# Start-up order of the first weight unit, and explicit waits for constants, decayed operands and reused value banks

A Trainium2 kernel in raw Bass, reviewed for correctness before it was run.

## The reference

~~~python
import jax, jax.numpy as jnp
from jax import lax
import numpy as np
D_MODEL = 2048
BATCH = 1
SEQ = 256
DEPTH = 2
N_A_LAYERS = DEPTH // 2
N_B_LAYERS = DEPTH - N_A_LAYERS
EXPAND = 2
D_INNER = EXPAND * D_MODEL
HG_KEY_DIM = 128
HG_HEADS = D_MODEL // HG_KEY_DIM
HG_KEY_TOTAL = HG_HEADS * HG_KEY_DIM
HG_VAL_DIM = D_INNER // HG_HEADS
HG_CHUNK = 64
MLA_HEADS = 32
Q_LORA = 768
KV_LORA = 512
NOPE_DIM = 128
ROPE_DIM = 64
V_DIM = 128
ATTN_BLOCK = 128
ROPE_THETA = 10000.0
EPS = 1e-6
kernel_name = "yoco_hgrn2_mla_hybrid"
def rmsnorm(x, g):
    xf = x.astype(jnp.float32)
    y = xf * lax.rsqrt(jnp.mean(xf * xf, axis=-1, keepdims=True) + EPS)
    return (y * g.astype(jnp.float32)).astype(x.dtype)
def rope_tables(seq):
    pos = jnp.arange(seq, dtype=jnp.float32)
    inv_freq = ROPE_THETA ** (-jnp.arange(0, ROPE_DIM, 2, dtype=jnp.float32) / ROPE_DIM)
    ang = pos[:, None] * inv_freq[None, :]
    return jnp.cos(ang), jnp.sin(ang)
def apply_rope(x, cos, sin):
    xf = x.astype(jnp.float32)
    x1, x2 = jnp.split(xf, 2, axis=-1)
    out = jnp.concatenate([x1 * cos - x2 * sin, x2 * cos + x1 * sin], axis=-1)
    return out.astype(x.dtype)
def hgrn2_mixer(h, w_in, g_norm, w_out, lb):
    B, S, _ = h.shape
    proj = h @ w_in
    q, f, i, g = jnp.split(proj, [HG_KEY_TOTAL, 2 * HG_KEY_TOTAL, 2 * HG_KEY_TOTAL + D_INNER], axis=-1)
    ff = f.astype(jnp.float32)
    lb = lb.astype(jnp.float32)
    log_f = jnp.log(lb + (1.0 - lb) * jax.nn.sigmoid(ff))
    k = (1.0 - lb) * jax.nn.sigmoid(-ff)
    nc = S // HG_CHUNK
    def to_chunks(t, d):
        return t.astype(jnp.float32).reshape(B, nc, HG_CHUNK, HG_HEADS, d).transpose(1, 0, 3, 2, 4)
    qc, kc, gc = to_chunks(q, HG_KEY_DIM), to_chunks(k, HG_KEY_DIM), to_chunks(log_f, HG_KEY_DIM)
    vc = to_chunks(i, HG_VAL_DIM)
    causal = jnp.tril(jnp.ones((HG_CHUNK, HG_CHUNK), dtype=bool))
    def step(state, inp):
        q_, k_, v_, g_ = inp
        b = jnp.cumsum(g_, axis=2)
        o_inter = jnp.einsum('bhck,bhkv->bhcv', q_ * jnp.exp(b), state)
        rel = b[:, :, :, None, :] - b[:, :, None, :, :]
        decay = jnp.exp(jnp.where(causal[None, None, :, :, None], rel, -jnp.inf))
        scores = jnp.einsum('bhtk,bhsk,bhtsk->bhts', q_, k_, decay)
        o_intra = jnp.einsum('bhts,bhsv->bhtv', scores, v_)
        b_last = b[:, :, -1:, :]
        new_state = jnp.exp(b_last[:, :, 0, :])[..., None] * state + \
            jnp.einsum('bhsk,bhsv->bhkv', k_ * jnp.exp(b_last - b), v_)
        return new_state, o_inter + o_intra
    state0 = jnp.zeros((B, HG_HEADS, HG_KEY_DIM, HG_VAL_DIM), jnp.float32)
    _, o = lax.scan(step, state0, (qc, kc, vc, gc))
    o = o.transpose(1, 0, 3, 2, 4).reshape(B, S, HG_HEADS, HG_VAL_DIM).astype(h.dtype)
    o = rmsnorm(o, g_norm).reshape(B, S, D_INNER)
    return (o * jax.nn.silu(g)) @ w_out
def shared_mla_kv(stream, kv_in_norm_g, w_kv_down, kv_norm_g, w_kv_up, cos, sin):
    B, S, _ = stream.shape
    ckv = rmsnorm(stream, kv_in_norm_g) @ w_kv_down
    c, k_rope = jnp.split(ckv, [KV_LORA], axis=-1)
    kv = (rmsnorm(c, kv_norm_g) @ w_kv_up).reshape(B, S, MLA_HEADS, NOPE_DIM + V_DIM)
    k_nope, v = jnp.split(kv, [NOPE_DIM], axis=-1)
    k_rope = apply_rope(k_rope, cos, sin)
    return k_nope, k_rope, v
def causal_mla_attention(q_nope, q_rope, k_nope, k_rope, v):
    B, S, H, _ = q_nope.shape
    nb = S // ATTN_BLOCK
    scale = (NOPE_DIM + ROPE_DIM) ** -0.5
    key_pos = jnp.arange(S)
    def to_blocks(t):
        return t.reshape(B, nb, ATTN_BLOCK, *t.shape[2:]).swapaxes(0, 1)
    def one_block(args):
        qn, qr, start = args
        s = jnp.einsum('bqhd,bkhd->bhqk', qn, k_nope) + jnp.einsum('bqhr,bkr->bhqk', qr, k_rope)
        s = s.astype(jnp.float32) * scale
        q_pos = start + jnp.arange(ATTN_BLOCK)
        s = jnp.where(key_pos[None, :] <= q_pos[:, None], s, -jnp.inf)
        p = jax.nn.softmax(s, axis=-1).astype(v.dtype)
        return jnp.einsum('bhqk,bkhd->bqhd', p, v)
    starts = jnp.arange(nb, dtype=jnp.int32) * ATTN_BLOCK
    out = lax.map(one_block, (to_blocks(q_nope), to_blocks(q_rope), starts))
    return out.swapaxes(0, 1).reshape(B, S, H, V_DIM)
def mla_query_mixer(h, w_in, q_norm_g, w_q_up, w_out, k_nope, k_rope, v, cos, sin):
    B, S, _ = h.shape
    cq, gate = jnp.split(h @ w_in, [Q_LORA], axis=-1)
    q = (rmsnorm(cq, q_norm_g) @ w_q_up).reshape(B, S, MLA_HEADS, NOPE_DIM + ROPE_DIM)
    q_nope, q_rope = jnp.split(q, [NOPE_DIM], axis=-1)
    q_rope = apply_rope(q_rope, cos[:, None, :], sin[:, None, :])
    attn = causal_mla_attention(q_nope, q_rope, k_nope, k_rope, v).reshape(B, S, D_INNER)
    return (attn * jax.nn.silu(gate)) @ w_out
def setup_inputs(seed: int = 0) -> dict:
    key = jax.random.key(seed)
    ks = jax.random.split(key, 20)
    def w(k, shape, fan_in):
        return jax.random.normal(k, shape, jnp.float32) * fan_in ** -0.5
    def gain(k, shape):
        return 1.0 + 0.02 * jax.random.normal(k, shape, jnp.float32)
    hg_in_cols = 2 * HG_KEY_TOTAL + 2 * D_INNER
    return {
        "x": jax.random.normal(ks[0], (BATCH, SEQ, D_MODEL), jnp.float32),
        "norm_g": gain(ks[1], (DEPTH, D_MODEL)),
        "hg_w_in": w(ks[2], (N_A_LAYERS, D_MODEL, hg_in_cols), D_MODEL),
        "hg_g_norm": gain(ks[3], (N_A_LAYERS, HG_VAL_DIM)),
        "hg_w_out": w(ks[4], (N_A_LAYERS, D_INNER, D_MODEL), D_INNER),
        "hg_lb": 0.5 * jax.random.normal(ks[5], (DEPTH, HG_KEY_TOTAL), jnp.float32),
        "kv_in_norm_g": gain(ks[6], (D_MODEL,)),
        "w_kv_down": w(ks[7], (D_MODEL, KV_LORA + ROPE_DIM), D_MODEL),
        "kv_norm_g": gain(ks[8], (KV_LORA,)),
        "w_kv_up": w(ks[9], (KV_LORA, MLA_HEADS * (NOPE_DIM + V_DIM)), KV_LORA),
        "mla_w_in": w(ks[10], (N_B_LAYERS, D_MODEL, Q_LORA + D_INNER), D_MODEL),
        "mla_q_norm_g": gain(ks[11], (N_B_LAYERS, Q_LORA)),
        "mla_w_q_up": w(ks[12], (N_B_LAYERS, Q_LORA, MLA_HEADS * (NOPE_DIM + ROPE_DIM)), Q_LORA),
        "mla_w_out": w(ks[13], (N_B_LAYERS, D_INNER, D_MODEL), D_INNER),
        "final_norm_g": gain(ks[14], (D_MODEL,)),
    }
def reference(x, norm_g, hg_w_in, hg_g_norm, hg_w_out, hg_lb, kv_in_norm_g, w_kv_down, kv_norm_g,
              w_kv_up, mla_w_in, mla_q_norm_g, mla_w_q_up, mla_w_out, final_norm_g):
    S = x.shape[1]
    cos, sin = rope_tables(S)
    lower_bounds = jnp.cumsum(jax.nn.softmax(hg_lb.astype(jnp.float32), axis=0), axis=0)
    h = x
    k_nope = k_rope = v = None
    for layer in range(DEPTH):
        if layer < N_A_LAYERS:
            h = h + hgrn2_mixer(rmsnorm(h, norm_g[layer]), hg_w_in[layer], hg_g_norm[layer],
                                hg_w_out[layer], lower_bounds[layer])
        else:
            j = layer - N_A_LAYERS
            if j == 0:
                k_nope, k_rope, v = shared_mla_kv(h, kv_in_norm_g, w_kv_down, kv_norm_g, w_kv_up, cos, sin)
            h = h + mla_query_mixer(rmsnorm(h, norm_g[layer]), mla_w_in[j], mla_q_norm_g[j],
                                    mla_w_q_up[j], mla_w_out[j], k_nope, k_rope, v, cos, sin)
    return rmsnorm(h, final_norm_g)
_drawn_inputs = setup_inputs
def setup_inputs(seed=0):
    import zlib
    import numpy as np
    out = dict(_drawn_inputs(seed))
    spreads = {}
    factors = {'hg_g_norm': 5.983,
     'kv_in_norm_g': 8.0,
     'kv_norm_g': 8.0,
     'mla_q_norm_g': 8.0,
     'final_norm_g': 2.785}
    for name, (base, spread) in spreads.items():
        noise = np.random.default_rng([zlib.crc32(name.encode()), seed]).standard_normal(out[name].shape)
        drawn = base * np.exp(spread * noise) if base else spread * noise
        out[name] = __import__('jax').numpy.asarray(drawn.astype(out[name].dtype))
    for name, factor in factors.items():
        out[name] = (out[name] * factor).astype(out[name].dtype)
    return out
~~~

## The kernel before

This version passed the check below.

Parts that the change does not touch are left out, as marked.

~~~python
import concourse.bass as bass
from concourse import mybir
from contextlib import ExitStack
TOKENS = 256
TILES = TOKENS // 128
D_MODEL = 2048
D_INNER = 4096
KEY_DIM = 128
HG_HEADS = 16
HG_VAL = 256
MLA_HEADS = 32
Q_LORA = 768
KV_LORA = 512
NOPE = 128
ROPE = 64
V_DIM = 128
EPS = 1e-6
ATT_SCALE = float(NOPE + ROPE) ** -0.5
MASKED = -1e30
SMALLEST_F = 1e-19
KT = D_MODEL // 128
KT_INNER = D_INNER // 128
KT_Q = Q_LORA // 128
KT_C = KV_LORA // 128
UNIT = 1024
UNIT_Q = 1152
RING = 4
AHEAD = 3
STEPS = 8
A_UNITS = 24
B_UNITS = 16
GROUPS = D_MODEL // 512
O_UNITS = KT_INNER // 2
KV_UNITS = 8
CQ_UNITS = 12
ROPE_UNITS = 2
C_UNITS = KV_UNITS + CQ_UNITS + ROPE_UNITS
A0 = 0
WO0 = A0 + STEPS * A_UNITS
KV0 = WO0 + GROUPS * O_UNITS
B0 = KV0 + C_UNITS
OUT0 = B0 + STEPS * B_UNITS
UNITS = OUT0 + GROUPS * O_UNITS
LEVELS = 8
LEVELS_AT = 9
SCORES_AT = (18, 19)
OUT_AT = 22
CONST_COLS = 128 + 128 + 256 + 256 + 384
LEVEL_COLS = (LEVELS - 1) * 128
MASK_COLS = LEVEL_COLS + 2 * 128
PAIR = 2 * TOKENS
GAIN_COLS = 3 * KT + KT_C + KT_Q + 2 + 2 * HG_HEADS
def build(nc, w_a, w_o, w_c, w_bkv, w_bq, w_bg, w_out, x, consts, masks, gains, final_g, out, h_store):
    fp32 = mybir.dt.float32
    f32r = mybir.dt.float32r
    ALU = mybir.AluOpType
    ACT = mybir.ActivationFunctionType
    AX = mybir.AxisListType
    ds = bass.ds
    ctx = ExitStack()
    with ctx:
        def sb(name, shape, dt=fp32, stack=ctx):
            return stack.enter_context(nc.sbuf_tensor(name, shape, dt))
        def sem(name):
            return ctx.enter_context(nc.semaphore(name))
# ... lines 66 to 100 left out
        h_flat = h[:, :, :].rearrange("p t n -> p (t n)")
        qk_dec = h_flat.rearrange("p (l e r t) -> p l e r t", l=LEVELS, e=2, r=2)
        mask_sb = sb("mask_sb", [128, MASK_COLS], stack=a_mem)
        lb_tmp = sb("lb_tmp", [128, 3, HG_HEADS], stack=a_mem)
        lb = sb("lb", [128, HG_HEADS], stack=a_mem)
        one_lb = sb("one_lb", [128, HG_HEADS], stack=a_mem)
        kq = sb("kq", [128, 2 * PAIR], stack=a_mem)
        ranges = sb("ranges", [128, 2 * PAIR], stack=a_mem)
        levels_mem = ExitStack()
        level_scores = sb("level_scores", [128, LEVEL_COLS], stack=levels_mem)
        levels_mem.close()
        att_lo = sb("att_lo", [128, 2, TILES, 128], f32r, stack=a_mem)
        cross_lo = sb("cross_lo", [128, 2, 128], f32r, stack=a_mem)
        sb("levels_rest", [128, LEVEL_COLS - (2 * TILES + 2) * 128], stack=a_mem)
        both_tiles = sb("both_tiles", [128, 2, 128], stack=a_mem)
        att = ranges[:, 0:512].rearrange("p (e t n) -> p e t n", e=2, t=TILES)
        cross_own = sb("cross_own", [128, 2 * 128 + 2 * TILES], stack=a_mem)
        att_hi = sb("att_hi", [128, 2, TILES, 128], f32r, stack=a_mem)
        cross_hi = sb("cross_hi", [128, 2, 128], f32r, stack=a_mem)
        own = cross_own[:, 256:256 + 2 * TILES]
        val_hi = sb("val_hi", [128, TILES, 512], f32r, stack=a_mem)
        val_lo = sb("val_lo", [128, TILES, 512], f32r, stack=a_mem)
        gate = sb("gate", [128, TILES, 512], stack=a_mem)
        a_mem.close()
        b_mem = ExitStack()
        cT_hi = sb("cT_hi", [128, KT_C, TOKENS], f32r, stack=b_mem)
        cT_lo = sb("cT_lo", [128, KT_C, TOKENS], f32r, stack=b_mem)
        cqT_hi = sb("cqT_hi", [128, KT_Q, TOKENS], f32r, stack=b_mem)
        cqT_lo = sb("cqT_lo", [128, KT_Q, TOKENS], f32r, stack=b_mem)
        k_nope = sb("k_nope", [128, 4, TOKENS], stack=b_mem)
        q_nope = sb("q_nope", [128, 4, TOKENS], stack=b_mem)
        q_rope = sb("q_rope", [128, 2, TOKENS], stack=b_mem)
        rot_sb = sb("rot_sb", [128, 2, TOKENS], stack=b_mem)
        k_even = sb("k_even", [128, TOKENS], stack=b_mem)
        k_odd = sb("k_odd", [128, TOKENS], stack=b_mem)
        v_sb = sb("v_sb", [128, TILES, 512], stack=b_mem)
        prob = sb("prob", [128, 2, 384], stack=b_mem)
# ... lines 138 to 150 left out
        ps = ctx.enter_context(nc.psum_tensor("ps", [128, 8 * 512], fp32))
# ... lines 152 to 157 left out
        gain_ready = sem("gain_ready")
        const_ready = sem("const_ready")
        x_again = [sem(f"x_again{g}") for g in range(GROUPS)]
        h_stored = sem("h_stored")
# ... lines 162 to 183 left out
        logf_ready = sem("logf_ready")
        q_ready = sem("q_ready")
        k_ready = sem("k_ready")
        behind_clear = sem("behind_clear")
# ... lines 188 to 195 left out
        parted = sem("parted")
        cross_ready = sem("cross_ready")
        score_done = sem("score_done")
        att_ready = sem("att_ready")
        val_ready = sem("val_ready")
        vlo_ready = sem("vlo_ready")
        own_added = sem("own_added")
        att_rounded = sem("att_rounded")
# ... lines 204 to 261 left out
        def b_cols(n):
            return UNIT_Q if 4 <= n % B_UNITS < 8 else UNIT
        def half(ap, level, i):
            return ap.rearrange("p e (b i m) -> p e b i m", i=2, m=1 << level)[:, :, :, i, :]
# ... lines 266 to 280 left out
        def unit_gains(unit):
# ... lines 282 to 292 left out
            else:
                return None
            width = UNIT // rows
            return [(gain[:, kt + e:kt + e + 1], slice(e * width, (e + 1) * width)) for e in range(rows)]
        def unit_number(base, i, per, n):
            return base + i * per + n if known(i) else base + n
        def x_bank(pair):
            return 2 + pair % 6
        @block.sync
        def _(sp):
            x_rows = x.rearrange("(t p) n -> p t n", p=128)
            def load_x(g, done, cols=slice(0, 512)):
                cols = slice(g * 512 + cols.start, g * 512 + cols.stop)
                sp.dma_start(h[:, :, cols], x_rows[:, :, cols]).then_inc(done, 16)
            def load(unit, s, src, cols):
                if not known(unit) or unit >= RING:
                    sp.wait_ge(lo_ready, unit - (RING - 1))
                sp.dma_start(w_raw[:, s, 0:cols], src).then_inc(raw_ready[s], 16)
            sp.dma_start(ident, consts[:, 0:128]).then_inc(ident_ready, 16)
            load_x(0, x_first, slice(0, 256))
            sp.dma_start(gain_sb[:, :], gains).then_inc(gain_ready, 16)
            load(0, 0, w_a[0], UNIT)
            load_x(0, x_ready[0], slice(256, 512))
            for n in range(1, GROUPS):
                load_x(n, x_ready[n])
                load(n, n, w_a[n], UNIT)
            for n in range(RING, 2 * RING):
                load(n, n - RING, w_a[n], UNIT)
            sp.dma_start(const_sb[:, 128:], consts[:, 128:]).then_inc(const_ready, 16)
            sp.dma_start(mask_sb[:, :], masks).then_inc(const_ready, 16)
            with sp.Fori(2, STEPS * A_UNITS // RING) as i:
                for n in range(RING):
                    load(i * RING + n, n, w_a[i * RING + n], UNIT)
            for n in range(RING):
                load(WO0 + n, slot(WO0, n), w_o[n], UNIT)
            sp.wait_ge(cross_done, STEPS)
            def store_stream(g):
                sp.wait_ge(h_ready, TILES * (g + 1))
                cols = slice(g * 512, (g + 1) * 512)
                sp.dma_start(h_store.rearrange("(t p) n -> p t n", p=128)[:, :, cols], h[:, :, cols]).then_inc(h_stored, 16)
            for i in range(1, GROUPS * O_UNITS // RING):
# ... lines 334 to 337 left out
                for n in range(RING):
                    load(WO0 + i * RING + n, n, w_o[i * RING + n], UNIT)
            for n in range(C_UNITS):
                load(KV0 + n, slot(KV0, n), w_c[n], UNIT)
                if n == RING:
                    store_stream(GROUPS - 1)
            with sp.Fori(0, STEPS) as j:
                for n in range(B_UNITS):
                    src = w_bkv[j * 4 + n] if n < 4 else w_bq[j * 4 + (n - 4)] if n < 8 else w_bg[j * 8 + (n - 8)]
                    load(j * B_UNITS + (B0 + n), slot(B0, n), src, b_cols(n))
            for n in range(2 * RING):
                load(OUT0 + n, slot(OUT0, n), w_out[n], UNIT)
            sp.wait_ge(yb_lo, STEPS)
            sp.wait_ge(h_stored, 16 * GROUPS)
            for i in range(2, GROUPS * O_UNITS // RING):
# ... lines 353 to 357 left out
                for n in range(RING):
                    load(OUT0 + i * RING + n, slot(OUT0, n), w_out[i * RING + n], UNIT)
            for part in range(TILES * GROUPS):
                tile, g = divmod(part, GROUPS)
# ... lines 362 to 408 left out
        def _(act):
            def split_hi(base, i, per, n, cols=UNIT):
                s = slot(base, n)
                turn = (base + n - s) // RING + 1
# ... lines 413 to 422 left out
                    act.activation(ms[:, t:t + 1], src[:, t:t + 1], ACT.Copy, scale=r_h2[:, square, t:t + 1],
                                   bias=EPS).then_inc(done, 1)
            def x_hi(pair):
                act.wait_ge(turned, pair + 1)
                for e in range(2):
                    kt = 2 * pair + e
                    act.activation(nT_hi[:, kt, :], bank(x_bank(pair))[:, e * TOKENS:(e + 1) * TOKENS], ACT.Copy,
                                   scale=g_hg[:, kt:kt + 1]).then_inc(n_hi, 1)
            def x_squares(g):
                if g == 0:
                    act.wait_ge(x_first, 16)
                act.wait_ge(x_ready[g], 16)
                for t in range(TILES):
                    if g:
                        act.wait_ge(sq_done, TILES * g + t - 1)
                    act.activation((kq, level_scores)[t][:, 0:512], h[:, t, g * 512:(g + 1) * 512], ACT.Square,
                                   accum_out=sums[:, 8 + 4 * t + g:9 + 4 * t + g]).then_inc(sq_done, 1)
            act.wait_ge(gain_ready, 16)
            x_hi(0)
            split_hi(A0, 0, A_UNITS, 0)
            x_hi(1)
            for n in range(1, AHEAD):
                split_hi(A0, 0, A_UNITS, n)
            def y_out(jp):
                def gate_sigmoid():
                    act.wait_ge(unit_done, jp * A_UNITS + A_UNITS)
                    for t in range(TILES):
                        last = act.activation(gate[:, t, :], bank(4 + t), ACT.Sigmoid, scale=r_x[:, t:t + 1])
                    last.then_inc(gsig_ready, 1)
                def turned_hi():
                    act.wait_ge(yturn_done, jp + 1)
                    for c in range(4):
                        last = act.activation(aT_hi[:, ds(jp * 4 + c, 1), :], ps[:, 4 * 512 + c * 256:4 * 512 + (c + 1) * 256],
                                              ACT.Copy, scale=g_o[:, c % 2:c % 2 + 1])
                    last.then_inc(y_hi, 1)
                return gate_sigmoid, turned_hi
            def a_step(j, first):
                if not first:
                    gate_sigmoid, turned_hi = y_out(j - 1)
                for n in range(A_UNITS):
                    split_hi(A0, j, A_UNITS, n + AHEAD)
                    if first and n + 2 < KT // 2:
                        x_hi(n + 2)
# ... lines 466 to 502 left out
                    if n == 17:
                        act.wait_ge(unit_done, j * A_UNITS + 16)
                        for t in range(TILES):
                            last = act.activation(val_hi[:, t, :], bank(2 + t), ACT.Copy, scale=r_x[:, t:t + 1])
                        last.then_inc(val_ready, 1)
                    if n == SCORES_AT[1]:
                        act.wait_ge(own_added, j + 1)
                        act.activation(att_hi[:, :, :, :], att[:, :, :, :], ACT.Copy)
                        act.activation(cross_hi[:, :, :].rearrange("p e n -> p (e n)"), cross_own[:, 0:256],
                                       ACT.Copy).then_inc(att_rounded, 1)
                    if n == OUT_AT:
# ... lines 514 to 534 left out
            for g in range(GROUPS):
                for n in range(O_UNITS):
                    split_hi(WO0, g, O_UNITS, n + AHEAD)
                    if g == 0 and n == 0:
                        gate_sigmoid()
# ... lines 540 to 545 left out
            for n in range(C_UNITS):
                split_hi(KV0, 0, 0, n + AHEAD)
                if n == 0:
                    h_squares(GROUPS - 1, h, GROUPS)
# ... lines 550 to 587 left out
            def b_step(j, first):
                if not first:
                    gate_sigmoid, turned_hi = yb_out(j - 1)
                for n in range(B_UNITS):
                    split_hi(B0, j, B_UNITS, n + AHEAD, b_cols(n + AHEAD))
                    if n == 0 and not first:
                        gate_sigmoid()
# ... lines 595 to 625 left out
            for g in range(GROUPS):
                for n in range(O_UNITS):
                    if g * O_UNITS + n + AHEAD < GROUPS * O_UNITS:
                        split_hi(OUT0, g, O_UNITS, n + AHEAD)
                    if g == 0 and n == 0:
                        gate_sigmoid()
# ... lines 632 to 639 left out
        def _(dve):
            def split_lo(base, i, per, n, cols=UNIT):
                s = slot(base, n)
                dve.wait_ge(hi_ready, i * per + (base + n + 1))
# ... lines 644 to 671 left out
            def factor_diagonal(r, norm):
                dve.wait_ge(norm_ready, norm)
                for t in range(TILES):
                    last = dve.tensor_scalar(diag[:, t * 128:(t + 1) * 128], ident, r[:, t:t + 1], None, ALU.mult)
                last.then_inc(diag_ready, 1)
            def take_factor(b, norm):
                dve.wait_ge(factor_done, norm)
                dve.tensor_copy(row_factor[:, :], bank(b)[:, 0:TOKENS]).then_inc(factor_ready, 1)
                dve.wait_ge(factor_ready, norm)
            def by_factor(dst, src, heads):
                return dve.tensor_tensor(dst.rearrange("p (i t) -> p i t", i=heads), src.rearrange("p (i t) -> p i t", i=heads),
                                         row_factor[:, None, :].to_broadcast([128, heads, TOKENS]), ALU.mult)
            def stream_sum(squares_done, squares, done):
                dve.wait_ge(squares_done, squares)
                dve.tensor_reduce(h_sums[:, :], sums[:, 8:16].rearrange("p (t g) -> p t g", t=TILES), AX.X,
                                  ALU.add).then_inc(h_sum, 1)
            dve.memset(ones[:, :], 1.0)
            dve.wait_ge(gain_ready, 16)
            x_lo(0)
            split_lo(A0, 0, A_UNITS, 0)
            x_lo(1)
            for n in range(1, AHEAD):
                split_lo(A0, 0, A_UNITS, n)
            def y_out(jp):
                def gated():
                    dve.wait_ge(gsig_ready, jp + 1)
                    for t in range(TILES):
                        last = dve.scalar_tensor_tensor(out=gate[:, t, :], in0=bank(4 + t), scalar=r_x[:, t:t + 1],
                                                        in1=gate[:, t, :], op0=ALU.mult, op1=ALU.mult)
                    last.then_inc(silu_ready, 1)
                    dve.wait_ge(silu_ready, jp + 1)
                    dve.wait_ge(o_norm, jp + 1)
                    for t in range(TILES):
                        for e in range(2):
                            cols = gate[:, t, e * HG_VAL:(e + 1) * HG_VAL]
                            i = 2 * t + e
                            last = dve.scalar_tensor_tensor(
                                out=cols, in0=ps[:, 6 * 512 + i * HG_VAL:6 * 512 + (i + 1) * HG_VAL],
                                scalar=rnorm[:, i:i + 1], in1=cols, op0=ALU.mult, op1=ALU.mult)
                    last.then_inc(y_ready, 1)
                def turned_lo():
                    dve.wait_ge(y_hi, jp + 1)
                    for c in range(4):
                        last = lo_part(dve, aT_lo[:, ds(jp * 4 + c, 1), :], ps[:, 4 * 512 + c * 256:4 * 512 + (c + 1) * 256],
                                       g_o[:, c % 2:c % 2 + 1], aT_hi[:, ds(jp * 4 + c, 1), :])
                    last.then_inc(y_lo, 1)
                return gated, turned_lo
            def a_step(j, first):
                def decayed(level):
                    dve.wait_ge(decay_ready, j * LEVELS + (level + 1))
                    if level == 0:
                        dve.wait_ge(k_ready, j + 1)
                    for into, tokens in places(level, kq):
                        last = dve.tensor_tensor(into, into, tokens, ALU.mult)
                    last.then_inc(qk_ready, 1)
                def take_scores(head):
                    base = (6, 0)[head] * 512
                    dve.wait_ge(score_done, j * 2 + (head + 1))
                    if head or not first:
                        dve.wait_ge(summed, j * 2 + head)
                    dve.tensor_tensor(level_scores[:, :], ps[:, base:base + LEVEL_COLS], mask_sb[:, 0:LEVEL_COLS],
                                      ALU.mult).then_inc(masked_ready, 1)
                    dve.wait_ge(masked_ready, j * 2 + (head + 1))
                    dve.tensor_reduce(both_tiles[:, head, :], level_scores[:, :].rearrange("p (l t) -> p t l", l=LEVELS - 1),
                                      AX.X, ALU.add).then_inc(summed, 1)
                    dve.wait_ge(summed, j * 2 + (head + 1))
                    dve.tensor_tensor(att[:, head, :, :], both_tiles[:, head, None, :].to_broadcast([128, TILES, 128]),
                                      mask_sb[:, LEVEL_COLS:].rearrange("p (t n) -> p t n", t=TILES),
                                      ALU.mult).then_inc(parted, 1)
                def add_own():
                    dve.wait_ge(cross_done, j + 1)
                    dve.tensor_copy(cross_own[:, :], bank(2)[:, 0:256 + 2 * TILES]).then_inc(cross_ready, 1)
                    dve.wait_ge(cross_ready, j + 1)
                    dve.wait_ge(parted, j * 2 + 2)
                    for head in range(2):
                        for tile in range(TILES):
                            i = TILES * head + tile
                            scores = att[:, head, tile, :]
                            last = dve.scalar_tensor_tensor(out=scores, in0=ident, scalar=own[:, i:i + 1], in1=scores,
                                                            op0=ALU.mult, op1=ALU.add)
                    last.then_inc(own_added, 1)
                    dve.wait_ge(att_rounded, j + 1)
                    for lo, whole, high in ((att_lo[:, :, :, :], att[:, :, :, :], att_hi[:, :, :, :]),
                                            (cross_lo[:, :, :], cross_own[:, 0:256].rearrange("p (e n) -> p e n", e=2), cross_hi[:, :, :])):
                        last = dve.tensor_tensor(lo, whole, high.bitcast(fp32), ALU.subtract)
                    last.then_inc(att_ready, 1)
                if not first:
                    gated, turned_lo = y_out(j - 1)
                for n in range(A_UNITS):
                    split_lo(A0, j, A_UNITS, n + AHEAD)
                    if first and n + 2 < KT // 2:
                        x_lo(n + 2)
                    if first and n == 2:
                        layer_logits()
                    if first and n == 4:
                        lower_bounds()
                    if first and n == 5:
                        stream_sum(sq_done, TILES * GROUPS, 1)
                    if first and n == 6:
                        factor_diagonal(r_x, 1)
                    if n == 0 and not first:
# ... lines 773 to 775 left out
                    if n == 7:
                        dve.wait_ge(unit_done, j * A_UNITS + 8)
                        if first:
                            take_factor(6, 1)
                        for mem, b, done in ((ranges, 1, f_ready), (kq, 0, q_ready)):
                            dve.tensor_tensor(q_side(mem), bank(b).rearrange("p (e t n) -> p e t n", e=2, t=TILES),
                                              row_factor[:, :].rearrange("p (t n) -> p t n", t=TILES)[:, None]
                                              .to_broadcast([128, 2, TILES, 128]), ALU.mult).then_inc(done, 1)
                    if n == 8:
                        dve.wait_ge(sig_ready, j * 2 + 2)
                        dve.tensor_scalar(q_side(ranges), q_side(ranges), SMALLEST_F, None, ALU.max).then_inc(sig_clamped, 1)
                        if first:
                            dve.wait_ge(lb_step, 7)
                        for e in range(2):
                            head = kq[:, :].rearrange("p (c e r n) -> p e r c n", c=2, e=2, r=2)[:, e, 0]
                            last = dve.tensor_scalar(head, head, one_lb[:, ds(j * 2 + e, 1)], None, ALU.mult)
                        last.then_inc(k_ready, 1)
                    if LEVELS_AT <= n < LEVELS_AT + LEVELS:
                        decayed(n - LEVELS_AT)
                    if n == LEVELS_AT + LEVELS:
                        dve.wait_ge(qk_ready, j * LEVELS + LEVELS)
                        for tile in range(TILES):
                            k_mem = tile_side(kq, tile, 0)
                            last = dve.tensor_tensor(k_mem, k_mem, tile_side(kq, tile, 1), ALU.mult)
                        last.then_inc(own_ready, 1)
                    if n in SCORES_AT:
                        take_scores(SCORES_AT.index(n))
                    if n == 17:
                        dve.wait_ge(val_ready, j + 1)
                        for t in range(TILES):
                            last = lo_part(dve, val_lo[:, t, :], bank(2 + t), r_x[:, t:t + 1], val_hi[:, t, :])
                        last.then_inc(vlo_ready, 1)
                    if n == SCORES_AT[1]:
                        add_own()
            a_step(0, True)
            with dve.Fori(1, STEPS) as j:
                a_step(j, False)
            def residual(g, stream, loaded, banks, done):
                dve.wait_ge(loaded, 16)
                dve.wait_ge(unit_done, done)
                for t in range(TILES):
                    cols = stream[:, t, g * 512:(g + 1) * 512]
                    dve.tensor_tensor(cols, bank(banks + t), cols, ALU.add).then_inc(h_ready, 1)
            def turned_stream_lo(g):
# ... lines 820 to 824 left out
            for g in range(GROUPS):
                for n in range(O_UNITS):
                    split_lo(WO0, g, O_UNITS, n + AHEAD)
                    if g == 0 and n == 0:
                        gated()
# ... lines 830 to 835 left out
            for n in range(C_UNITS):
                split_lo(KV0, 0, 0, n + AHEAD)
                if n == 0:
                    residual(GROUPS - 1, h, x_again[GROUPS - 1], 2 * ((GROUPS - 1) % 2), KV0)
# ... lines 840 to 900 left out
            def b_step(j, first):
# ... lines 902 to 916 left out
                for n in range(B_UNITS):
                    split_lo(B0, j, B_UNITS, n + AHEAD, b_cols(n + AHEAD))
                    if n == 0 and not first:
                        gated()
# ... lines 921 to 956 left out
            for g in range(GROUPS):
                for n in range(O_UNITS):
                    if g * O_UNITS + n + AHEAD < GROUPS * O_UNITS:
                        split_lo(OUT0, g, O_UNITS, n + AHEAD)
                    if g == 0 and n == 0:
                        gated()
# ... lines 963 to 977 left out
        def _(pe):
# ... lines 979 to 1036 left out
            def a_step(j, first):
# ... lines 1038 to 1044 left out
                def cross_and_own():
                    pe.wait_ge(vlo_ready, j + 1)
                    pe.wait_ge(own_ready, j + 1)
                    for head in range(2):
# ... lines 1049 to 1055 left out
                for n in range(A_UNITS):
                    u = n % 8
                    kts = (2 * u, 2 * u + 1)
                    if n < 8:
                        if first:
                            pe.wait_ge(n_lo, 2 * u + 2)
                        elif n == 0:
                            pe.wait_ge(o_sq, j)
                        parts = [(4 * e + m, kts[e], m * TOKENS, u == 0 and e == 0 and m % 2 == 0, u == 7 and e == 1)
                                 for e in range(2) for m in range(4)]
                        turned_out(A0, j, A_UNITS, n, nT, parts)
                        if first and n + 2 < KT // 2:
                            turn_x(n + 2)
                        if first and n == 7:
                            factor_rows(6, 1)
                    elif n < 16:
                        if n == 8 and not first:
                            pe.wait_ge(val_ready, j)
                        natural(A0, j, A_UNITS, n, nT, kts, 512, (2, 3), u == 0, u == 7)
                    else:
                        if n == 16 and not first:
                            pe.wait_ge(y_lo, j)
                        natural(A0, j, A_UNITS, n, nT, kts, 512, (4, 5), u == 0, u == 7)
                    if n == 2 and not first:
                        pe.wait_ge(y_ready, j)
                        turn_y(gate, 4, yturn_done)
                    if n in SCORES_AT:
                        scores(SCORES_AT.index(n))
                    if n == SCORES_AT[1]:
                        cross_and_own()
                    if n == OUT_AT:
                        pe.wait_ge(att_ready, j + 1)
                        for e in range(2):
                            v = slice(e * HG_VAL, (e + 1) * HG_VAL)
                            at0, at1, cross = ([hi, lo] for hi, lo in ((att_hi[:, e, 0, :], att_lo[:, e, 0, :]),
                                                                      (att_hi[:, e, 1, :], att_lo[:, e, 1, :]),
                                                                      (cross_hi[:, e, :], cross_lo[:, e, :])))
                            for b, pairs in ((6, ((at0, 0),)), (7, ((cross, 0), (at1, 1)))):
                                for k, (a, t) in enumerate(pairs):
# ... lines 1095 to 1103 left out
                    for n in range(O_UNITS):
                        if g == 0 and n == 0:
                            extra(0)
                        if g == 1 and n == 0:
                            extra(1)
                        if g >= 2 and n == 0:
                            pe.wait_ge(h_ready, TILES * (h_before + g - 1))
                        if g == 0 and n == O_UNITS - 2:
                            pe.wait_ge(y_count, STEPS)
                        b = 2 * (g % 2)
                        natural(base, g, O_UNITS, n, aT, (2 * n, 2 * n + 1), 512, (b, b + 1), n == 0, n == O_UNITS - 1)
                        if n == 2:
                            turn(g)
            def wo_banks(g):
                if g == 0:
                    pe.wait_ge(o_sq, STEPS)
                else:
                    pe.wait_ge(val_ready, STEPS)
            def wo_turn(g):
                if g == 0:
                    pe.wait_ge(y_ready, STEPS)
                    turn_y(gate, 4, yturn_done)
                else:
                    turn_stream(g - 1)
            project(WO0, 0, y_lo, wo_banks, wo_turn)
            def rotated(dst, src):
                return pe.matmul(dst, rotate, src, start=True, stop=True)
            for n in range(C_UNITS):
                if n < 8:
                    if n == 0:
                        pe.wait_ge(h_ready, TILES * 3)
                    pe.wait_ge(stream_lo, n // 2 + 1)
                    natural(KV0, 0, 0, n, nT, (2 * n, 2 * n + 1), 512, (0, 1), n == 0, n == 7)
                elif n < KV_UNITS + 8:
                    u = n - KV_UNITS
# ... lines 1139 to 1161 left out
            def b_step(j, first):
# ... lines 1163 to 1190 left out
                for n in range(B_UNITS):
# ... lines 1192 to 1212 left out
                        for place in range(9):
                            kt, m = divmod((n - 4) * 9 + place, 6)
                            at = (4 * 512 + m * TOKENS) if m < 4 else (m - 4) * TOKENS
                            parts.append((place, kt, at, kt == 0 and m % 2 == 0, kt == KT_Q - 1))
                        turned_out(B0, j, B_UNITS, n, cqT, parts)
                    else:
                        if n == 8:
                            pe.wait_ge(v_ready, j + 1)
                        u = n - 8
                        natural(B0, j, B_UNITS, n, nT, (2 * u, 2 * u + 1), 512, (2, 3), u == 0, u == 7)
                    if n == 0 and first:
                        pe.wait_ge(c_scaled, 6)
                        for kt in range(KT_Q):
                            for t in range(TILES):
                                at = 4 * 512 + kt * TOKENS + t * 128
                                mm = pe.transpose(ps[:, at:at + 128], cq_nat[t][:, kt * 128:(kt + 1) * 128], ident)
                        mm.then_inc(c_turned, 1)
                        pe.wait_ge(kr_raw, 1)
                        rotated(bank(7)[:, 256:512], rot_sb[:, 0, :]).then_inc(kr_rot, 1)
                    if n == 2 and not first:
                        pe.wait_ge(yb_ready, j)
                        turn_y(gate_b, 6, ybturn_done)
                    if n == 8:
                        pe.wait_ge(qr_raw, j + 1)
                        rotated(bank(1), q_rope[:, :, :].rearrange("p i t -> p (i t)")).then_inc(qr_rot, 1)
                    if n == 10:
                        pe.wait_ge(qn_ready, j + 1)
                        pe.wait_ge(qr_step, j * 3 + 3)
                        if first:
                            pe.wait_ge(kr_step, 6)
                        head_scores(0)
                    if n == 12:
                        turn_probs(0)
                        if not first:
                            pe.wait_ge(yb_lo, j)
# ... lines 1248 to 1273 left out
def constants():
# ... lines 1275 to 1282 left out
    ang = np.tile((pos[:, None] * freq[None, :]).astype(np.float32)[token_order()].T, (4, 1))
# ... lines 1284 to 1294 left out
def kernel(x, norm_g, hg_w_in, hg_g_norm, hg_w_out, hg_lb, kv_in_norm_g, w_kv_down, kv_norm_g,
# ... lines 1296 to 1308 left out
    parts = [qf, w_in[:, 2 * key:2 * key + D_INNER], w_in[:, 2 * key + D_INNER:]]
    w_a = np.stack([units(p, 2, 512) for p in parts], axis=1).reshape(STEPS * A_UNITS, 128, UNIT)
    w_o = units(a["w_o"][0], 2, 512).reshape(-1, 128, UNIT)
    rope2 = np.concatenate([a["kv"][:, KV_LORA:]] * 2, axis=1)
    mw = a["mw"][0]
    w_c = np.concatenate([units(w, rows, cols).reshape(-1, 128, UNIT) for w, rows, cols in (
        (a["kv"][:, :KV_LORA], 2, 512), (mw[:, :512], 2, 512), (mw[:, 512:Q_LORA], 4, 256), (rope2, 8, 128))])
    up = a["up"].reshape(KV_LORA, STEPS, 4, 2, 128)
    w_bkv = np.stack([units(up[:, :, :, i].reshape(KV_LORA, -1), 2, 512) for i in range(2)],
                     axis=1).reshape(-1, 128, UNIT)
    qup = a["qup"][0].reshape(Q_LORA, STEPS, 4, NOPE + ROPE)
    qcols = np.concatenate([qup[..., :NOPE].reshape(Q_LORA, STEPS, -1), qup[..., NOPE:].reshape(Q_LORA, STEPS, -1)], axis=2)
    w_bq = qcols.reshape(KT_Q, 128, STEPS, 6, 128).transpose(2, 0, 3, 1, 4).reshape(STEPS, 4, 9, 128, 128)
    w_bq = np.ascontiguousarray(w_bq.transpose(0, 1, 3, 2, 4)).reshape(-1, 128, UNIT_Q)
    w_bg = units(mw[:, Q_LORA:], 2, 512).reshape(-1, 128, UNIT)
    w_out = units(a["mo"][0], 2, 512).reshape(-1, 128, UNIT)
    gains = np.ascontiguousarray(np.concatenate(
        [by_column(v) for v in (a["norm_g"][0], a["norm_g"][1], a["kvin"], a["kvn"], a["qn"][0], a["g_norm"][0],
                                a["lb"][0], a["lb"][1])], axis=1))
    arrays = dict(w_a=w_a, w_o=w_o, w_c=w_c, w_bkv=w_bkv, w_bq=w_bq, w_bg=w_bg, w_out=w_out,
                  x=a["x"][0][token_order()], consts=constants(), masks=score_masks(), gains=gains,
                  final_g=a["fin"].reshape(1, -1))
    arrays = {k: np.ascontiguousarray(v) for k, v in arrays.items()}
    nc = bacc.Bacc("TRN2", target_bir_lowering=False, num_devices=1)
    args = {k: nc.dram_tensor(k, v.shape, mybir.dt.from_np(v.dtype), kind="ExternalInput").ap()
            for k, v in arrays.items()}
    args["out"] = nc.dram_tensor("out", (1, TOKENS, D_MODEL), mybir.dt.float32, kind="ExternalOutput").ap()
    args["h_store"] = nc.dram_tensor("h_store", (TOKENS, D_MODEL), mybir.dt.float32, kind="Internal").ap()
# ... lines 1337 to 1340 left out
~~~

## The change

The first weight unit is loaded and split into its high and low parts before the gains arrive, so that this work no longer sits behind the gain load and the first transposed input tile. Several orderings that held only through other waits are now written where they matter: masks before the score products, the constants before the rotary matmul, the query product before the decay product, and both vector-engine reads of banks 2 and 3 before those banks are written again. An unused constant is removed, and the whole cross scores get a named view.

~~~diff
--- before.py
+++ after.py
@@ -7,9 +7,8 @@
 D_INNER = 4096
 KEY_DIM = 128
 HG_HEADS = 16
 HG_VAL = 256
-MLA_HEADS = 32
 Q_LORA = 768
 KV_LORA = 512
 NOPE = 128
 ROPE = 64
@@ -114,11 +113,12 @@
         sb("levels_rest", [128, LEVEL_COLS - (2 * TILES + 2) * 128], stack=a_mem)
         both_tiles = sb("both_tiles", [128, 2, 128], stack=a_mem)
         att = ranges[:, 0:512].rearrange("p (e t n) -> p e t n", e=2, t=TILES)
         cross_own = sb("cross_own", [128, 2 * 128 + 2 * TILES], stack=a_mem)
+        cross_whole = cross_own[:, 0:256].rearrange("p (e n) -> p e n", e=2)
+        own = cross_own[:, 256:256 + 2 * TILES]
         att_hi = sb("att_hi", [128, 2, TILES, 128], f32r, stack=a_mem)
         cross_hi = sb("cross_hi", [128, 2, 128], f32r, stack=a_mem)
-        own = cross_own[:, 256:256 + 2 * TILES]
         val_hi = sb("val_hi", [128, TILES, 512], f32r, stack=a_mem)
         val_lo = sb("val_lo", [128, TILES, 512], f32r, stack=a_mem)
         gate = sb("gate", [128, TILES, 512], stack=a_mem)
         a_mem.close()
@@ -309,10 +309,10 @@
                     sp.wait_ge(lo_ready, unit - (RING - 1))
                 sp.dma_start(w_raw[:, s, 0:cols], src).then_inc(raw_ready[s], 16)
             sp.dma_start(ident, consts[:, 0:128]).then_inc(ident_ready, 16)
             load_x(0, x_first, slice(0, 256))
+            load(0, 0, w_a[0], UNIT)
             sp.dma_start(gain_sb[:, :], gains).then_inc(gain_ready, 16)
-            load(0, 0, w_a[0], UNIT)
             load_x(0, x_ready[0], slice(256, 512))
             for n in range(1, GROUPS):
                 load_x(n, x_ready[n])
                 load(n, n, w_a[n], UNIT)
@@ -436,11 +436,11 @@
                     if g:
                         act.wait_ge(sq_done, TILES * g + t - 1)
                     act.activation((kq, level_scores)[t][:, 0:512], h[:, t, g * 512:(g + 1) * 512], ACT.Square,
                                    accum_out=sums[:, 8 + 4 * t + g:9 + 4 * t + g]).then_inc(sq_done, 1)
+            split_hi(A0, 0, A_UNITS, 0)
             act.wait_ge(gain_ready, 16)
             x_hi(0)
-            split_hi(A0, 0, A_UNITS, 0)
             x_hi(1)
             for n in range(1, AHEAD):
                 split_hi(A0, 0, A_UNITS, n)
             def y_out(jp):
@@ -685,11 +685,11 @@
                 dve.wait_ge(squares_done, squares)
                 dve.tensor_reduce(h_sums[:, :], sums[:, 8:16].rearrange("p (t g) -> p t g", t=TILES), AX.X,
                                   ALU.add).then_inc(h_sum, 1)
             dve.memset(ones[:, :], 1.0)
+            split_lo(A0, 0, A_UNITS, 0)
             dve.wait_ge(gain_ready, 16)
             x_lo(0)
-            split_lo(A0, 0, A_UNITS, 0)
             x_lo(1)
             for n in range(1, AHEAD):
                 split_lo(A0, 0, A_UNITS, n)
             def y_out(jp):
@@ -719,8 +719,9 @@
             def a_step(j, first):
                 def decayed(level):
                     dve.wait_ge(decay_ready, j * LEVELS + (level + 1))
                     if level == 0:
+                        dve.wait_ge(q_ready, j + 1)
                         dve.wait_ge(k_ready, j + 1)
                     for into, tokens in places(level, kq):
                         last = dve.tensor_tensor(into, into, tokens, ALU.mult)
                     last.then_inc(qk_ready, 1)
@@ -751,9 +752,9 @@
                                                             op0=ALU.mult, op1=ALU.add)
                     last.then_inc(own_added, 1)
                     dve.wait_ge(att_rounded, j + 1)
                     for lo, whole, high in ((att_lo[:, :, :, :], att[:, :, :, :], att_hi[:, :, :, :]),
-                                            (cross_lo[:, :, :], cross_own[:, 0:256].rearrange("p (e n) -> p e n", e=2), cross_hi[:, :, :])):
+                                            (cross_lo[:, :, :], cross_whole, cross_hi[:, :, :])):
                         last = dve.tensor_tensor(lo, whole, high.bitcast(fp32), ALU.subtract)
                     last.then_inc(att_ready, 1)
                 if not first:
                     gated, turned_lo = y_out(j - 1)
@@ -798,8 +799,10 @@
                             k_mem = tile_side(kq, tile, 0)
                             last = dve.tensor_tensor(k_mem, k_mem, tile_side(kq, tile, 1), ALU.mult)
                         last.then_inc(own_ready, 1)
                     if n in SCORES_AT:
+                        if first:
+                            dve.wait_ge(const_ready, 2 * 16)
                         take_scores(SCORES_AT.index(n))
                     if n == 17:
                         dve.wait_ge(val_ready, j + 1)
                         for t in range(TILES):
@@ -1069,9 +1072,10 @@
                         if first and n == 7:
                             factor_rows(6, 1)
                     elif n < 16:
                         if n == 8 and not first:
-                            pe.wait_ge(val_ready, j)
+                            pe.wait_ge(vlo_ready, j)
+                            pe.wait_ge(cross_ready, j)
                         natural(A0, j, A_UNITS, n, nT, kts, 512, (2, 3), u == 0, u == 7)
                     else:
                         if n == 16 and not first:
                             pe.wait_ge(y_lo, j)
@@ -1117,9 +1121,10 @@
             def wo_banks(g):
                 if g == 0:
                     pe.wait_ge(o_sq, STEPS)
                 else:
-                    pe.wait_ge(val_ready, STEPS)
+                    pe.wait_ge(vlo_ready, STEPS)
+                    pe.wait_ge(cross_ready, STEPS)
             def wo_turn(g):
                 if g == 0:
                     pe.wait_ge(y_ready, STEPS)
                     turn_y(gate, 4, yturn_done)
@@ -1226,8 +1231,9 @@
                             for t in range(TILES):
                                 at = 4 * 512 + kt * TOKENS + t * 128
                                 mm = pe.transpose(ps[:, at:at + 128], cq_nat[t][:, kt * 128:(kt + 1) * 128], ident)
                         mm.then_inc(c_turned, 1)
+                        pe.wait_ge(const_ready, 2 * 16)
                         pe.wait_ge(kr_raw, 1)
                         rotated(bank(7)[:, 256:512], rot_sb[:, 0, :]).then_inc(kr_rot, 1)
                     if n == 2 and not first:
                         pe.wait_ge(yb_ready, j)
~~~

## The check

The check is the build for the chip, then a run in the instruction-level simulator with its race detector on. The run must end, and the outputs must be finite and agree with the reference within bounds. The ways it can end:

A. it passes
B. a data race: two accesses to the same memory (SBUF, PSUM or DRAM) that nothing orders, a PSUM bank conflict among them
C. a semaphore race: a wait that different increments can meet, or an increment or clear that is not ordered with a wait and can change what the wait sees
D. deadlock or hang: instructions wait on each other for ever, whether the build finds the cycle, the simulator stops, or the run times out
E. NaN or inf turns up in an output or on the way
F. wrong values: finite, but they differ from the reference by more than the check allows
G. a read of memory that was never written or still holds another tile's data, or an access out of bounds
H. the build refuses the kernel: no space, an operand or instruction that the hardware rules do not allow, or a check of the builder such as low-precision accumulation
I. the chip stops the program with an error

## The review, before the run

**Start-up order.** SP now issues `load(0, 0, w_a[0], UNIT)` before the gain load. Unit 0 is below `RING`, so neither transfer waits.

On ACT, `split_hi(A0, 0, A_UNITS, 0)` now precedes `act.wait_ge(gain_ready, 16)` and `x_hi(0)`. It needs the raw unit in slot 0, on its first use.
- Every visible gain read (such as `g_hg` in `x_hi`) still follows the wait.
- A0's weights should need no gain, because `x_hi` already scales `nT_hi` by `g_hg`. The branches of `unit_gains` are not shown.

On DVE, `split_lo` waits for `hi_ready` 1, which ACT now raises without PE. PE's transposes do not depend on unit 0, so no cycle arises.

`lo_ready` 1 no longer implies `n_lo` 2. Its two visible kinds of consumer do not need that:
- PE also waits `n_lo, 2 * u + 2` before each early unit.
- SP's load of unit 4 waits `lo_ready` 1 only to overwrite raw slot 0, which both splits have then read.

The orders of `hi_ready`, `lo_ready`, `n_hi` and `n_lo` are each unchanged.

**`q_ready` in `decayed`.** DVE raises it once per step at n == 7, in the loop over `(kq, 0, q_ready)`. The wait for j + 1 comes at n == 9 of the same step. Eight increments meet waits 1 to 8, and the producer is always earlier in the same stream.

**`const_ready`.** Two SP transfers add 16 each, for `const_sb[:, 128:]` and `mask_sb`. A wait for 32 therefore needs both, and no partial mix can meet it. SP issues them after the load of unit 7, which needs `lo_ready` 4. DVE has finished that many splits long before n == 18, so the new wait in front of `take_scores` cannot block its own producer. It is emitted only in the peeled first step. PE's wait in the first `b_step` comes much later.

**Banks 2 and 3 at n == 8.** The readers in step j-1 of what PE writes there from n == 8 on are:
- ACT's `val_hi` copy
- DVE's `lo_part`
- DVE's copy of `bank(2)` into `cross_own`

PE now waits `vlo_ready` j and `cross_ready` j.
- Dropping `val_ready` is sound. DVE executes `dve.wait_ge(val_ready, j + 1)` before the `lo_part` whose last instruction raises `vlo_ready`, so ACT's read is ordered through DVE. `cross_and_own` already relied on this path when it wrote bank 2 behind `vlo_ready` alone.
- `cross_ready` rises once per step, on the copy itself.
- There is no deadlock. `add_own` needs `cross_done` j, which PE issues at n == 19 of step j-1. PE also waits `att_ready` j at n == 22, and that follows both semaphores, so the new waits are already met at j = 1 to 7.

**`wo_banks(1)`.** It writes banks 2 and 3 after `vlo_ready` 8 and `cross_ready` 8. Both totals are exactly 8. The `g == 0` branch still waits `o_sq`.

**Views.** `cross_whole` is the same rearranged `cross_own[:, 0:256]`, now named. Moving `own` allocates nothing, so no address changes. Shapes in the subtraction are identical: [128, 2, 128] on all three operands.

**Removed constant.** No shown line uses `MLA_HEADS`. The host packing writes `STEPS, 4` instead. A use in an omitted line would stop the kernel before the build.

**Numerics.** No arithmetic changes. The rounding splits and accumulation orders are the same.

**Least trusted place.** This is the early split of unit 0, because the bodies of `split_hi` and `unit_gains` are partly hidden. A gain read there would now race the gain load. The scaling in `x_hi` argues against one.

Chances: A 93%, B 2%, C 1%, D 1%, E 0.5%, F 0.5%, G 0.5%, H 1%, I 0.5%.

Forecast: A.

## The result

The version passed the check.

## Which parts matter

Each of these was run through the same check:

- the change without its part at lines 723 to 755 (from `dve.wait_ge(k_ready, j + 1)`) of the kernel before: passed the check
- the change without its part at lines 802 to 1073 (from `take_scores(SCORES_AT.index(n))`) of the kernel before: passed the check
- the change without its part at lines 1121 to 1230 (from `pe.wait_ge(val_ready, STEPS)`) of the kernel before: passed the check

## Why

Apart from the clean-up, the change has two kinds of edits: it moves unit 0's split ahead of the gains, and it writes out orderings that other waits already gave. The version passed. Three runs, each without one group of the added waits, also passed, and so did the kernel before. For the check, then, no group was needed on its own.

**Banks 2 and 3 at n == 8 of trip j.** PE must not overwrite them while trip j-1's readers still run.
- Earlier in its own stream, in trip j-1 at n == 19, PE ran `pe.wait_ge(vlo_ready, j + 1)` in `cross_and_own`. With that trip's number, this is the value j.
- At n == 22 it ran `pe.wait_ge(att_ready, j + 1)`, again the value j. DVE raises `att_ready` in `add_own` only after `dve.wait_ge(cross_ready, j + 1)`.
- Both new waits are therefore already met when PE reaches them. The run without lines 802 to 1073, which restores `pe.wait_ge(val_ready, j)`, passed.
- Dropping `val_ready` is safe because DVE waits for it before the `lo_part` that raises `vlo_ready`, so ACT's read lies behind the same count.

A slip to `j + 1` in the new `vlo_ready` wait would hang (not run). PE would stand at n == 8. DVE raises that count at n == 17 after `val_ready`, and ACT raises `val_ready` only after `act.wait_ge(unit_done, j * A_UNITS + 16)`. That count covers units 8 to 15, which PE has yet to issue.

**`wo_banks(1)`.** The same two PE waits in the eighth step had reached 8, so the new waits for `STEPS` add no blocking. The run without lines 1121 to 1230 passed.

**`const_ready`.** Two transfers add 16 each, and both new waits ask for `2 * 16`. While both are in flight, a wait for 16 could be met by a mixture of the two (not run). The Trainium skill's "DMA: Bandwidth & Descriptors" says that up to 16 engines finish independently and that two transfers on one semaphore can fill each other's count.

The wait cannot block its own producer. SP reaches the constants after loading unit 7, which needs `lo_ready` 4. DVE makes three splits before the step and the fourth at its n == 0, long before the first `take_scores` at n == 18.

**`q_ready`.** It is raised once per step at n == 7, and `decayed(0)` waits for j + 1 at n == 9, later in the same stream. The Trainium skill's "VectorE: DVE Perf Modes" says that two operations on that engine do not order a write and a following read by themselves, so the wait states a real dependency. The run without lines 723 to 755 passed. That run does not show which other path orders the query product.

**Start-up.** `split_hi` for unit 0, whose body is partly hidden, should need the raw unit and not PE, and `split_lo` follows it. `x_hi` and `x_lo` stay behind `gain_ready`, and PE still waits `n_lo, 2 * u + 2` before each early unit. A gain wait moved below `x_hi(0)` would let `g_hg` be read before its load landed (not run).

**Not settled.** No run isolates the start-up reorder within the change, and no timing was taken. Which path orders the masks and the rotary constants without the new `const_ready` waits is not established either.

## On a chip

A simulator pass leaves open whether the PSUM hand-offs hold under real timing: the Trainium skill's "PSUM — Partial Sum Buffer" says that two engines on one bank and quadrant at the same time raise an error on the chip and can lose data. By the printed waits, banks 2 and 3 are handed over at the changed places by completion counts, which is the guard that page asks for. Nothing shown measures whether the earlier load and split save time on a chip.

## The review in hindsight

The forecast was right. The deciding step was counting the new waits at n == 8 against the previous trip: "the new waits are already met at j = 1 to 7". It also proved the dropped `val_ready` covered through DVE's own wait, which made the replacement safe and not merely different.

The step was right but took a longer way than the code offers. For `vlo_ready` it went through `att_ready`, which "follows both semaphores". PE's own `pe.wait_ge(vlo_ready, j + 1)` in `cross_and_own` settles it directly. The review quoted that place only as a precedent for bank 2.

It also did not carry the finding on to `wo_banks(1)`, where the same two PE waits already hold at 8. The run without that part confirms that those waits were not needed for the check. The doubt it kept over a gain read inside the early split was not borne out by the run.

## What to carry to other kernels

When a change replaces or adds a wait, first look for waits the same engine has already made earlier in its stream, trip by trip. If they cover the new count and nothing lowers it in between, the wait can neither block nor repair anything, and leaving it out should not change the result, as with the bank waits here. When a wait is dropped, name the other engine's wait that still covers each reader. When two transfers in flight together share a semaphore, wait for their full sum, since a smaller count does not say which one has landed.
